# A change to a kernel

A Trainium2 kernel in Tile. Each change is traced through the code before it is run; then its result is given, and at the end why.

## The inputs

From the reference program:

~~~python
D_MODEL = 1024
BATCH = 1
SEQ = 1024
DEPTH = 2
N_MIXERS = 2
CONV_WIDTH = 3
HEAD_DIM = 64
N_Q_HEADS = D_MODEL // HEAD_DIM
N_KV_HEADS = 4
GROUP = N_Q_HEADS // N_KV_HEADS
WINDOW = 128
BLOCK = 128
D_FF = ((8 * D_MODEL // 3 + 255) // 256) * 256
QKV_WIDTH = (N_Q_HEADS + 2 * N_KV_HEADS) * HEAD_DIM
N_CONV_LAYERS = (DEPTH + 1) // 2
N_ATTN_LAYERS = DEPTH // 2
EPS = 1e-6
kernel_name = "hybrid_shortconv_swa_sink_alibi_swiglu"
_drawn_inputs = setup_inputs
def setup_inputs(seed: int = 0) -> dict:
    key = jax.random.key(seed)
    ks = jax.random.split(key, 14)
    f32 = jnp.float32
    d = D_MODEL
    def w(k, shape, fan_in):
        return jax.random.normal(k, shape, f32) * (fan_in ** -0.5)
    return {
        "x": jax.random.normal(ks[0], (BATCH, SEQ, d), f32),
        "conv_w_in": w(ks[1], (N_CONV_LAYERS, d, 3 * d), d),
        "conv_w": w(ks[2], (N_CONV_LAYERS, CONV_WIDTH, d), CONV_WIDTH),
        "conv_w_out": w(ks[3], (N_CONV_LAYERS, d, d), d),
        "attn_w_qkv": w(ks[4], (N_ATTN_LAYERS, d, QKV_WIDTH), d),
        "attn_q_gain": 1.0 + 0.05 * jax.random.normal(ks[5], (N_ATTN_LAYERS, HEAD_DIM), f32),
        "attn_k_gain": 1.0 + 0.05 * jax.random.normal(ks[6], (N_ATTN_LAYERS, HEAD_DIM), f32),
        "attn_sinks": 0.5 * jax.random.normal(ks[7], (N_ATTN_LAYERS, N_Q_HEADS), f32),
        "attn_w_o": w(ks[8], (N_ATTN_LAYERS, N_Q_HEADS * HEAD_DIM, d), N_Q_HEADS * HEAD_DIM),
        "norm_mixer": 1.0 + 0.05 * jax.random.normal(ks[9], (DEPTH, d), f32),
        "norm_ffn": 1.0 + 0.05 * jax.random.normal(ks[10], (DEPTH, d), f32),
        "ffn_w_gate_up": w(ks[11], (DEPTH, d, 2 * D_FF), d),
        "ffn_w_down": w(ks[12], (DEPTH, D_FF, d), D_FF),
    }
def setup_inputs(seed=0):
    import zlib
    import numpy as np
    out = dict(_drawn_inputs(seed))
    spreads = {}
    factors = {'attn_q_gain': 6.288, 'attn_k_gain': 6.275, 'attn_sinks': 200.0}
    for name, (base, spread) in spreads.items():
        noise = np.random.default_rng([zlib.crc32(name.encode()), seed]).standard_normal(out[name].shape)
        drawn = base * np.exp(spread * noise) if base else spread * noise
        out[name] = __import__('jax').numpy.asarray(drawn.astype(out[name].dtype))
    for name, factor in factors.items():
        out[name] = (out[name] * factor).astype(out[name].dtype)
    return out
~~~

## The kernel

This version passes the check below. Parts that the changes do not touch are left out, as marked.

~~~python
import heapq
from collections import deque
from contextlib import ExitStack
from types import SimpleNamespace
import concourse.bass as bass
import concourse.tile as tile
from concourse import mybir
from concourse._compat import with_exitstack
F32 = mybir.dt.float32
F32R = mybir.dt.float32r
AF = mybir.ActivationFunctionType
ALU = mybir.AluOpType
P = 128
D = 1024
T = 1024
NK = D // P
NB = T // P
HD = 64
NH = 16
# ... lines 20 to 24 left out
NKV = 4
SLOPES = [2.0 ** (-8.0 * (h + 1) / NH) for h in range(NH)]
QUAD = NH // NKV
# ... lines 28 to 33 left out
C_ID = C_ONES + 1
C_OWN = C_ID + P
# ... lines 36 to 41 left out
HALF = T // 2
# ... lines 43 to 45 left out
MM = 0.2265
LEAD = 13.0
@with_exitstack
def trunk_kernel(ctx: ExitStack, tc: tile.TileContext, xT, small, table, w_in, w_out, w_kv, w_q, w_o, w_gu, w_dn, out):
    nc = tc.nc
    sb = ctx.enter_context(tc.tile_pool(name="sb", bufs=1))
    pm = ctx.enter_context(tc.tile_pool(name="pm", bufs=1, space=bass.MemoryType.PSUM))
    dve, act, pool, pe = nc.vector, nc.scalar, nc.gpsimd, nc.tensor
    uid = [0]
    acc_tags = deque(f"acc{i}" for i in range(4))
    def slot(tag, shape=(P, D), dtype=F32, bufs=1):
        uid[0] += 1
# ... lines 58 to 68 stand in the diff
    class Weights:
        def __init__(self, tags=None):
            self.tags = tags
            self.raw = slot(tags[0]) if tags else slot("WR", bufs=2)
            self.hi = self.lo = None
        def alloc(self):
            if self.tags:
                self.hi, self.lo = (slot(t, dtype=F32R) for t in self.tags[1:])
                return
            self.hi = slot("WH", dtype=F32R, bufs=2)
            self.lo = slot("WL", dtype=F32R, bufs=2)
        def load(self, src, k0, n):
            c = slice(k0 * P, (k0 + n) * P)
            nc.sync.dma_start(self.raw[:, c].rearrange("p (k c) -> p k c", c=P), src)
        def load_pairs(self, src, k0, n):
            c = slice(k0 * P, (k0 + n) * P)
            p = slice(k0 // 2 * P, (k0 + n + 1) // 2 * P)
# ... lines 86 to 89 left out
        def split(self, k0, n, hi_eng, lo_eng):
            c = slice(k0 * P, (k0 + n) * P)
            if self.hi is None:
                self.alloc()
            if hi_eng is act:
                act.copy(self.hi[:, c], self.raw[:, c])
            else:
                hi_eng.tensor_copy(self.hi[:, c], self.raw[:, c])
            lo_eng.tensor_tensor(self.lo[:, c], self.raw[:, c], plain(self.hi)[:, c], ALU.subtract)
    def load_w(src, n, hi_eng=act, lo_eng=dve):
        w = Weights()
        w.load(src, 0, n)
        w.split(0, n, hi_eng, lo_eng)
        return w
    SPARE = ("P0", "P1")
    class Acc:
        def __init__(self, tags=("acc", "acc")):
            self.parts = [(bank(tags[h]), slice(h * 512, h * 512 + 512)) for h in range(len(tags))]
        def half(self, h):
            return self.parts[h][0]
    def product_step(ps, w, xs, k, first, last):
        wh = w.hi[:, k * P : (k + 1) * P]
        wl = w.lo[:, k * P : (k + 1) * P]
        for j in (0, 1):
            for h in (0, 1):
                c = slice(h * 512, h * 512 + 512)
                pe.matmul(ps.half(h), wh, xs[:, j, c], start=first and j == 0, stop=False)
            yield
        for h in (0, 1):
            c = slice(h * 512, h * 512 + 512)
            pe.matmul(ps.half(h), wl, xs[:, 0, c], start=False, stop=last)
        yield
    def product(ps, w, operands, n=None):
# ... lines 123 to 125 left out
    def product_by_halves(ps, w, operands, n, chunk):
        i = 0
        for k0 in range(0, n, chunk):
            for h in (0, 1):
                c = slice(h * 512, h * 512 + 512)
                if k0 == 0:
                    ps.parts.append((bank("acc"), c))
                for k in range(k0, k0 + chunk):
                    kc = slice(k * P, (k + 1) * P)
# ... lines 135 to 145 left out
    def run(gen):
        for _ in gen:
# ... lines 148 to 155 left out
    for tag in ("WR", "WH", "WL"):
        slot(tag, bufs=2)
# ... lines 158 to 163 left out
    ident = cst[:, C_ID : C_ID + P]
    ones = cst[:, C_ONES : C_ONES + 1]
    own = cst[:, C_OWN : C_OWN + P].bitcast(mybir.dt.int32)
    state = {}
    def finish_x(stage, m, first, hi_eng=act, ss_eng=pool, parts=1):
# ... lines 169 to 173 left out
        cs = [slice(i * D // parts, (i + 1) * D // parts) for i in range(parts)]
        for c in cs:
            if hi_eng is act:
                act.activation(xs[:, 0, c], X[m][:, c], AF.Copy, scale=g)
            else:
                hi_eng.tensor_scalar(xs[:, 0, c], X[m][:, c], g, None, ALU.mult)
        for c in cs:
            dve.scalar_tensor_tensor(xs[:, 1, c], X[m][:, c], g, plain(xs[:, 0, c]), ALU.mult, ALU.subtract)
        if first:
            state["ss"] = slot("G1")
            act.activation(state["ss"], X[m], AF.Square)
        else:
            sq = slot(("G2", "G11")[m % 2])
            act.activation(sq, X[m], AF.Square)
            ss_eng.tensor_tensor(state["ss"], state["ss"], sq, ALU.add)
    def rsqrt(y, m, shape):
        t = slot("rs_t", shape, bufs=2)
        act.activation(t, m, AF.Ln)
        act.activation(y, t, AF.Exp, scale=-0.5)
        dve.tensor_tensor(t, y, y, ALU.mult)
        dve.tensor_tensor(t, t, m, ALU.mult)
        dve.tensor_scalar(t, t, -0.5, 1.5, ALU.mult, ALU.add)
        dve.tensor_tensor(y, y, t, ALU.mult)
    def token_r():
        r = slot("r", (P, NB))
        m = slot("rs_m", (P, NB))
        for h in range(2):
            c = slice(h * 4, h * 4 + 4)
# ... lines 202 to 205 left out
    def token_mean(h, m):
        ps = bank("P3")
        ss = state["ss", h]
        for b in range(4):
            pe.matmul(ps[:, b : b + 1], ss[:, b * P : (b + 1) * P], ones, start=True, stop=True)
        dve.tensor_scalar(m, ps[:, 0:4], 1.0 / D, EPS, ALU.mult, ALU.add)
    def token_r_rows():
        ss = state["ss"]
        one = slot("s0", (P, P), F32R)
        dve.memset(plain(one), 1.0)
        hi, lo = slot("G3", dtype=F32R), slot("G4", dtype=F32R)
        m, t, rb = slot("G2"), slot("G5"), slot("G0")
        for h in range(2):
            c = slice(h * 512, h * 512 + 512)
            act.copy(hi[:, c], ss[:, c])
            dve.tensor_tensor(lo[:, c], ss[:, c], plain(hi)[:, c], ALU.subtract)
            ps = bank(("P2", "P3")[h])
            pe.matmul(ps, one, hi[:, c], start=True, stop=False)
            pe.matmul(ps, one, lo[:, c], start=False, stop=True)
            dve.tensor_scalar(m[:, c], ps, 1.0 / D, EPS, ALU.mult, ALU.add)
            act.activation(t[:, c], m[:, c], AF.Ln)
            act.activation(rb[:, c], t[:, c], AF.Exp, scale=-0.5)
            dve.tensor_tensor(t[:, c], rb[:, c], rb[:, c], ALU.mult)
            dve.scalar_tensor_tensor(t[:, c], t[:, c], -0.5, m[:, c], ALU.mult, ALU.mult)
            dve.scalar_tensor_tensor(rb[:, c], t[:, c], 1.5, rb[:, c], ALU.add, ALU.mult)
        return rb
    def add_x(m, ps):
        for src, c in ps.parts:
            dve.tensor_tensor(X[m][:, c], src, X[m][:, c], ALU.add)
    def residual_tile(src, operands, m):
        w = load_w(src, len(operands))
        ps = Acc()
# ... lines 238 to 242 left out
    def conv_layer():
# ... lines 244 to 253 left out
        def load_x(k, c=slice(0, D)):
# ... lines 255 to 257 left out
        dve.memset(plain(zero), 0.0)
        ps = bank("P3")
        for _ in range(WARM):
            pe.matmul(ps, zero[:, :P], zero, start=True, stop=True)
        load_x(0, slice(0, 512))
        load_b(0, 1)
        load_x(0, slice(512, D))
# ... lines 265 to 268 left out
        for k in range(NK):
# ... lines 270 to 275 left out
            if k < 2 or k % 2 == 0:
                n = 1 if k < 2 else 2
                for w in (wb, wx, wc):
                    w.split(k, n, act, dve)
# ... lines 280 to 286 left out
        for k in range(0, NK, 2):
            wc1.split(k, 2, act, dve)
        line = Line()
        at = line.at
        line.end = -2 * 18 * MM
        for k in (NK - 2, NK - 1):
            for ps, w in ((ps_b, wb), (ps_x, wx), (ps_c, wc)):
                line.work(6, run, product_step(ps, w, xs[k], k, False, k == NK - 1))
        rows = [None, None]
        r = {}
        def mean():
            ps = bank("P3")
            for b in range(NB):
                pe.matmul(ps[:, b : b + 1], state["ss"][:, b * P : (b + 1) * P], ones, start=True, stop=True)
            r["m"] = slot("rs_m", (P, NB))
            r["r"] = slot("r", (P, NB))
            dve.tensor_scalar(r["m"], ps[:, 0:NB], 1.0 / D, EPS, ALU.mult, ALU.add)
            rsqrt(r["r"], r["m"], (P, NB))
        def turn():
            for h in (0, 1):
                rows[h] = bank(("P2", "P3")[h])
                for b in range(4):
                    row = r["r"][:, 4 * h + b : 4 * h + b + 1]
                    pe.transpose(rows[h][:, b * P : (b + 1) * P], row.to_broadcast([P, P]), ident)
        at(-7.6, mean)
        at(-5.0, turn)
        tools = scheme(line, ["G0", "G3", "G6", "G7", "G1", "G2", "G4", "G5"])
# ... lines 314 to 340 left out
        kept = {name: tc.dram_tile((P, T), F32, name=f"in_{name}") for name in ("b0", "x0", "c0", "c1")}
        def keep(name, ps, tag, t):
            it = {}
            def copy(i):
                if not it:
                    it["x"] = slot(tag)
                act.copy(it["x"][:, halves[i]], ps.half(i))
            at(t, copy, 0)
            at(t + 0.05, copy, 1)
            at(t + 1.3, lambda: nc.sync.dma_start(kept[name], it["x"]))
        def scale(h, m):
            c = halves[h]
            g = cst[:, C_GAIN + m : C_GAIN + m + 1]
            dve.scalar_tensor_tensor(X[m][:, c], X[m][:, c], g, rows[h], ALU.mult, ALU.mult)
        T2 = {}
        def t_sum(out_, a, b):
            dve.tensor_tensor(out_(), a(), b(), ALU.subtract)
        def part(p, odd, h):
            return lambda: X[2 * p + odd][:, halves[h]]
        def t2(p):
            def get():
                if p // 2 not in T2:
                    T2[p // 2] = slot("WL", (P, 2, HALF), bufs=2)
# ... lines 364 to 368 left out
        for p in range(4):
            t = -3.2 + 1.4 * p
            at(t, scale, 0, 2 * p)
            put(0, p, part(p, 0, 0), t + 0.7)
            t = 10.0 + 1.5 * p
            at(t, scale, 0, 2 * p + 1)
            put(1, p, part(p, 1, 0), t + 0.7)
            t = 18.5 + 1.7 * p
            at(t, scale, 1, 2 * p + 1)
            put(6, p, part(p, 1, 1), t + 0.7)
            t = 27.0 + 3.4 * p
            at(t, scale, 1, 2 * p)
# ... lines 381 to 393 left out
        for _ in range(3 * NK):
            line.work(2, next, c1)
        keep("c1", ps_c1, "G9", line.end + 0.05)
        Y = {}
        sa_tags = ["G11", "G10", "G8", "G9", "G11", "G8", "G9", "G8", "G9", "G8"]
        def taps(j, h, u_of, t):
            w = [cst[:, C_CONV + i * NK + j : C_CONV + i * NK + j + 1] for i in range(NCONV)]
            c = halves[h]
            def first():
                if h == 0:
                    Y[j] = slot(f"X{j}")
                act.activation(Y[j][:, c], u_of()[:, c], AF.Copy, scale=w[2])
            def add(s):
                a = max(c.start, s)
                y = Y[j][:, a : c.stop]
                dve.scalar_tensor_tensor(y, u_of()[:, a - s : c.stop - s], w[2 - s], y, ALU.mult, ALU.add)
            at(t, first)
            at(t + 0.8, add, 1)
            at(t + 0.85, add, 2)
# ... lines 413 to 415 left out
        def unit_product(u, k, tag, direct):
# ... lines 417 to 433 left out
            t = line.end
            def sa(i):
                return units[u, "sa"][:, halves[i]]
            def add(x):
                dve.tensor_tensor(x(), get(), x(), ALU.add)
            s3 = lambda: units[u, "s3"]
            flat = lambda: units[u, "sa"]
            def c22():
                dve.tensor_tensor(s3(), units[u, "b"], s3(), ALU.add)
            if k == 0:
                def f():
                    units[u, "sa"] = slot(sa_tags[u])
                    act.copy(sa(0), get())
# ... lines 447 to 623 left out
    class Line:
# ... lines 625 to 629 left out
        def at(self, t, f, *args):
            self.n += 1
            heapq.heappush(self.heap, (t, self.n, f, args))
        def work(self, n, f, *args):
            self.parts.append((self.end, f, args))
            self.end += n * MM
        def until(self, t):
            while self.heap and self.heap[0][0] <= t + 1e-6:
                _, _, f, args = heapq.heappop(self.heap)
# ... lines 639 to 651 left out
    def weight_sums(dst, w1, w2, j0, n, raw_tag, sum_tag, line=None, t=0.0):
# ... lines 653 to 659 left out
        def add():
# ... lines 661 to 696 left out
        at = line.at
# ... lines 698 to 721 left out
        def split_granule(it, raw_of, n, room, t, lo_eng=dve):
# ... lines 723 to 784 left out
    def channel_mixer(layer, next_stage, src_of, operands, raw_tags, extra_tags, slots, line, lead_in):
        at = line.at
# ... lines 787 to 833 left out
        def tail_item(h, m, k0=0):
            c = slice(h * HALF, h * HALF + HALF)
            tail_part(h, m, range(k0, n_op))
            get = tails[h, m][1]
            t = line.end
            def square():
                if layer and h == 0 and m == 0:
                    units["sq"] = slot("A2", (P, 3, HALF))
                if m == 0:
                    state["ss", h] = units["sq"][:, 2] if layer and h == 0 else slot(f"s{h}", (P, HALF))
                    act.activation(state["ss", h], X[m][:, c], AF.Square)
# ... lines 845 to 850 left out
            at(t + 0.05, lambda: dve.tensor_tensor(X[m][:, c], get(), X[m][:, c], ALU.add))
            at(t + 0.8, square)
            at(t + 0.9, lambda: nc.gpsimd.dma_start(xres[m][:, c], X[m][:, c]))
            if m:
                at(t + 1.6, lambda: dve.tensor_tensor(state["ss", h], state["ss", h], units["sq", h, m], ALU.add))
        B, put = operands_of(line, slots)
        def half_chain(h, t):
            v = {}
            def mean():
                v["ps"] = bank("P3")
                ss = state["ss", h]
                for b in range(4):
                    pe.matmul(v["ps"][:, b : b + 1], ss[:, b * P : (b + 1) * P], ones, start=True, stop=True)
            def guess():
                v["m"] = slot("hr_m", (P, NB, 2), bufs=2)[:, 0:4, 0]
                v["r"] = slot("hr_t", (P, NB, 2), bufs=2)[:, 0:4, 0]
                dve.tensor_scalar(v["m"], v["ps"][:, 0:4], 1.0 / D, EPS, ALU.mult, ALU.add)
                rsqrt(v["r"], v["m"], (P, 4))
            def turn():
                units["rows", h] = bank("P2")
                for b in range(4):
                    row = v["r"][:, b : b + 1].to_broadcast([P, P])
                    pe.transpose(units["rows", h][:, b * P : (b + 1) * P], row, ident)
# ... lines 874 to 876 left out
        def scale(h, m):
            c = slice(h * HALF, h * HALF + HALF)
            g0 = C_GAIN + (1 if layer == 0 else 3) * NK
            g = cst[:, g0 + m : g0 + m + 1]
            dve.scalar_tensor_tensor(X[m][:, c], X[m][:, c], g, units["rows", h], ALU.mult, ALU.mult)
        first_items = lead_in(tail_part, tail_item)
        begin1 = line.end
# ... lines 884 to 921 left out
        for odd in (0, 1):
            if odd and whole:
                t = begin1 + 28.0
            for p in range(4):
                at(t, scale, 0, 2 * p + odd)
# ... lines 927 to 931 left out
        def t_lo(p):
            return X[2 * p][:, lo_half], X[2 * p][:, hi_half], X[2 * p + 1][:, lo_half], X[2 * p + 1][:, hi_half]
        def sum_t1(p):
            b11, b12, b21, b22 = t_lo(p)
            dve.tensor_tensor(b11, b12, b11, ALU.subtract)
        def sum_t2(p):
            if p % 2 == 0:
                T2[p // 2] = slot("WL", (P, 2, HALF), bufs=2)
            b11, b12, b21, b22 = t_lo(p)
            dve.tensor_tensor(T2[p // 2][:, p % 2], b22, b11, ALU.subtract)
        def sum_t3(p):
            b11, b12, b21, b22 = t_lo(p)
            dve.tensor_tensor(b12, b22, b12, ALU.subtract)
        def sum_t4(p):
            b11, b12, b21, b22 = t_lo(p)
            dve.tensor_tensor(b21, b21, T2[p // 2][:, p % 2], ALU.subtract)
        for p in range(4):
            at(t, scale, 1, 2 * p)
            at(t + 0.6, scale, 1, 2 * p + 1)
# ... lines 951 to 972 left out
        def unit_product(u, k, tag, direct):
# ... lines 974 to 977 left out
            if u < GROUP:
                srcs = {0: w_gu[layer, u][:, 0], 1: w_gu[layer, u][:, 1], 4: w_gu[layer, NF + u][:, 1]}
                if (k, u) in early:
                    it = early[k, u]
                    granule_work(it, 4, ops_of, 0, get, start, True)
                    if k < 2:
                        at(line.end, lambda: ring.append(it["tag"]))
# ... lines 985 to 994 left out
            t = line.end
# ... lines 996 to 998 left out
            if k == 0:
                def f():
                    units[u, "sa"] = slot(f"G{8 + u % 4}", (P, 2, HALF))
                    act.copy(sa(0), get())
                at(t + 0.05, f)
            if k == 1:
                at(t + 0.05, lambda: dve.tensor_tensor(sa(0), get(), sa(0), ALU.add))
                at(t + (unit + 0.7 if direct else 0.8), lambda: silu(sa(0)))
            if k == 2:
                at(t + 0.05, lambda: act.copy(sa(1), get()))
            def c22():
                dve.tensor_tensor(units[u, "s3"], units[u, "b"], units[u, "s3"], ALU.add)
            if k == 3:
                def f():
                    tag = f"s{u % 2}" if u not in (2, 3) else "X0" if u == 2 else "X2"
                    units[u, "s3"] = slot(tag, (P, HALF))
                    act.copy(units[u, "s3"], get())
# ... lines 1016 to 1028 left out
            if k == 6:
                at(t + 0.05, lambda: dve.tensor_tensor(sa(1), get(), sa(1), ALU.add))
                at(t + 0.8, lambda: silu(sa(1)))
                at(t + 1.6, lambda: dve.tensor_tensor(H[u][:, hi_half], units[u, "s3"], sa(1), ALU.mult))
                if u % 2:
# ... lines 1034 to 1036 left out
                    def f():
                        tt["a"], tt["b"] = slot("X5", (P, 2, HALF)), slot("X7", (P, 2, HALF))
                        he = H[u - 1]
                        dve.tensor_tensor(tt["b"][:, 1], he[:, hi_half], he[:, lo_half], ALU.subtract)
                        dve.tensor_tensor(tt["a"][:, 0], H[u][:, hi_half], tt["b"][:, 1], ALU.subtract)
                    def g():
                        dve.tensor_tensor(tt["a"][:, 1], H[u][:, hi_half], H[u - 1][:, hi_half], ALU.subtract)
                        dve.tensor_tensor(tt["b"][:, 0], H[u][:, lo_half], tt["a"][:, 0], ALU.subtract)
# ... lines 1045 to 1056 left out
        def unit_weights(u, t):
            it = {}
            def load1():
                units[u, "w1"] = slot("WR", (P, 2, 4 * P), bufs=2)
                nc.sync.dma_start(units[u, "w1"], w_gu[layer, u])
            def load2():
                units[u, "w2"] = slot("WH", (P, 2, 4 * P), bufs=2)
                nc.sync.dma_start(units[u, "w2"], w_gu[layer, NF + u])
            def first():
                a, b = (slot("WL", (P, 2, 4 * P), bufs=2) for _ in range(2))
# ... lines 1067 to 1081 left out
        def next_operand(m, h, t):
            c = slice(h * HALF, h * HALF + HALF)
            def hi():
# ... lines 1085 to 1087 left out
                act.activation(xs[m][:, 0, c], X[m][:, c], AF.Copy, scale=g)
            def lo():
                g = cst[:, C_GAIN + next_stage * NK + m : C_GAIN + next_stage * NK + m + 1]
                dve.scalar_tensor_tensor(xs[m][:, 1, c], X[m][:, c], g, plain(xs[m][:, 0, c]), ALU.mult, ALU.subtract)
            at(t, hi)
            at(t + 0.9, lo)
        def down_product(u, k, granules):
# ... lines 1095 to 1099 left out
            for g in granules:
                n = min(4, PAIRS - 4 * g)
                c = slice(4 * g * P, (4 * g + n) * P)
# ... lines 1103 to 1106 left out
            t = line.end
            m, h = {0: (m1, 0), 1: (m1, 0), 2: (m1, 1), 3: (m2, 1), 4: (m2, 0), 5: (m2, 1), 6: (m1, 1)}[k]
            c = slice(h * HALF, h * HALF + HALF)
            at(t + 0.05, lambda: dve.tensor_tensor(X[m][:, c], get(), X[m][:, c], ALU.add))
            if k in (0, 2, 3):
                return
            if next_stage is not None:
                at(t + 0.9, lambda: nc.sync.dma_start(xmid[m][:, c], X[m][:, c]))
            if next_stage is None:
# ... lines 1116 to 1118 left out
            def square():
                sq = slot(f"s{h}", (P, HALF)) if first else slot("WL", (P, HALF), bufs=2)
                act.activation(sq, X[m][:, c], AF.Square)
                if first:
                    state["ss", h] = sq
# ... lines 1124 to 1126 left out
            if not first:
                at(t + 1.6, lambda: dve.tensor_tensor(state["ss", h], state["ss", h], units["sq", k, u], ALU.add))
# ... lines 1129 to 1131 left out
        steady_begins = line.end
        steady(GROUP, 0)
        steady(GROUP, 1)
        begin = line.end + 7 * (NF - GROUP) * unit - 2 * unit
        for u in range(GROUP, NF):
            more = u + 1 < NF
            unit_weights(u, line.end)
# ... lines 1139 to 1194 left out
        assert abs(line.end - begin - GROUP * down) < 1e-3
        for k in range(1, KINDS):
            if k == KINDS - 1 and next_stage is not None:
                t = line.end
                for i, (m, h) in enumerate([(m, 0) for m in range(NK)] + [(m, 1) for m in range(1, NK, 2)]):
                    next_operand(m, h, t + 0.5 + 2.0 * i)
            for u in range(GROUP):
                down_product(u, k, [0, 1, 2])
        if layer == 0:
            for i in range(2 * GROUP):
                u = i // 2
                weight_sums(
                    first_sums[1][u], w_gu[1, u], w_gu[1, NF + u], 2 * (i % 2), 2, "WL", "WL", line, begin + 20.0 + 12.0 * i
                )
        return SimpleNamespace(xs=xs, ring=ring, begin=begin)
    def attention_layer(line, mixer):
# ... lines 1211 to 1218 stand in the diff
            act.preload_act_table_set("natural_log_exp_and_others")
            sinks = cst[:, C_SINK : C_SINK + NH]
            dve.tensor_scalar(sinks, sinks, -1.0, None, ALU.mult)
            state["qkg"] = slot("qkg", (P, 1))
            dve.scalar_tensor_tensor(
                state["qkg"], cst[:, C_QG : C_QG + 1], -1.0 / HD**0.5, cst[:, C_KG : C_KG + 1], ALU.mult, ALU.mult
            )
        at(end0 - 24.0, prepare)
        tok = {}
        def token_r(h):
            c = slice(h * 4, h * 4 + 4)
            if h == 0:
                tok["r"], tok["m"], tok["eps"] = slot("r", (P, NB)), slot("rs_m", (P, NB)), slot("eps_r", (P, NB))
            token_mean(h, tok["m"][:, c])
            rsqrt(tok["r"][:, c], tok["m"][:, c], (P, 4))
            dve.tensor_scalar(tok["eps"][:, c], tok["m"][:, c], EPS, None, ALU.mult)
        at(end0 - 9.0, token_r, 0)
        at(end0 + 4.5, token_r, 1)
        WKV, WQ = {}, {}
        raw = {}
        def load_kv(j):
            raw["kv", j] = slot(f"G{8 + j}", (P, 2, 2 * NKV * HD))
            nc.sync.dma_start(raw["kv", j], w_kv[:, 2 * j : 2 * j + 2, :])
        def split_kv(k):
            src = raw["kv", k // 2][:, k % 2]
            if k < 6:
                room = slot(("WR", "WH", "WL")[k // 2], (P, 2, 2 * NKV * HD), F32R, bufs=2)
            else:
                if k == 6:
                    raw["a2"] = slot("A2", (P, 2, 2, 2 * NKV * HD), F32R)
                room = raw["a2"][:, k - 6]
            WKV[k] = room
            return split_steps(room[:, 0], room[:, 1], src)
# ... lines 1252 to 1254 left out
        def split_q(k):
            if k < 4:
                room = slot(("A3", "A0", "A1", "A4")[k], (P, 2, D), F32R)
                WQ[k] = room[:, 0], room[:, 1]
            else:
                WQ[k] = tuple(slot(f"X{2 * (k - 4) + i}", dtype=F32R) for i in (0, 1))
            return split_steps(WQ[k][0], WQ[k][1], raw["q", k])
# ... lines 1262 to 1276 left out
        room = {}
        def load_table():
            room["T"] = slot("A5", (P, NH, P))
            nc.sync.dma_start(room["T"], table.rearrange("p (h c) -> p h c", c=P))
        at(end0 + 0.3, load_table)
        kv_ps, q_ps = {}, {}
        def piece(ps_of, b, k, w):
            def three():
                ps = ps_of()
                x = xs[k]
                t = slice(b * P, (b + 1) * P)
                hi, lo = w()
                pe.matmul(ps, x[:, 0, t], hi, start=k == 0, stop=False)
                pe.matmul(ps, x[:, 0, t], lo, start=False, stop=False)
                pe.matmul(ps, x[:, 1, t], hi, start=False, stop=k == NK - 1)
            line.work(3, three)
        def get_bank(d, key, tag):
            def get():
                if key not in d:
                    d[key] = bank(tag)
                return d[key]
# ... lines 1298 to 1319 stand in the diff
                room["side"] = slot("G11", (P, 2, QUAD * P))
            return room["side"][:, i]
        def kd_room():
            return side_room(0).rearrange("p (g e d) -> p g e d", e=2, d=HD)
        def scratch():
            return side_room(1)[:, 0 : NKV * HD].rearrange("p (g d) -> p g d", d=HD)
        def dv_room(b):
            if "dv" not in room:
                room["dv"] = slot("G10", (P, 2, NKV, 2, HD), F32R)
            return room["dv"][:, b % 2]
        def v_room(b):
            if "v" not in room:
                room["v"] = [slot(f"G{8 + i}", (P, 2, NKV, 2, HD), F32R) for i in (0, 1)]
            return room["v"][b % 4 // 2][:, b % 2]
        def kv_heads(b, h):
            return kv_ps[b][:, h * 256 : h * 256 + 256].rearrange("p (g d) -> p g d", d=HD)
        def kv_square(b):
            KV[b] = {}
            sq = KV[b]["sq"] = kv_heads(b, 1)
            act.activation(sq, kv_heads(b, 0), AF.Square)
        def kv_v_hi(b):
            act.activation(v_room(b)[:, :, 0, :], kv_heads(b, 1), AF.Copy, scale=tok["r"][:, b : b + 1])
        def kv_v_lo(b):
            v = v_room(b)
            dve.scalar_tensor_tensor(
                v[:, :, 1, :], kv_heads(b, 1), tok["r"][:, b : b + 1], plain(v[:, :, 0, :]), ALU.mult, ALU.subtract
            )
# ... lines 1347 to 1368 stand in the diff
        def key_hi(b, c):
            ps = KT[b, c][:, 0 : 2 * P].rearrange("p (g j) -> p g j", j=P)
            act.activation(key_rooms(c)[:, :, 0, b % 2, :], ps, AF.Copy, scale=state["qkg"])
        def key_lo(b, c):
            ps = KT.pop((b, c))[:, 0 : 2 * P].rearrange("p (g j) -> p g j", j=P)
            kz = key_rooms(c)
            dve.scalar_tensor_tensor(
                kz[:, :, 1, b % 2, :], ps, state["qkg"], plain(kz[:, :, 0, b % 2, :]), ALU.mult, ALU.subtract
            )
        def dv_sum(b):
            d, v, w = scratch(), plain(v_room(b)), plain(v_room(b - 1))
            pool.tensor_tensor(d, v[:, :, 0, :], w[:, :, 0, :], ALU.subtract)
            pool.tensor_tensor(d, d, v[:, :, 1, :], ALU.add)
            pool.tensor_tensor(d, d, w[:, :, 1, :], ALU.subtract)
        def dv_hi(b):
            act.copy(dv_room(b)[:, :, 0, :], scratch())
        def dv_lo(b):
            d = dv_room(b)
            pool.tensor_tensor(d[:, :, 1, :], scratch(), plain(d)[:, :, 0, :], ALU.subtract)
        QC, Q = {}, {}
        def q_heads(m):
            return q_ps[m].rearrange("p (h d) -> p h d", d=HD)
        def q_square(m):
            QC[m] = {"x": slot("s0", (P, 8, HD))}
            act.activation(QC[m]["x"], q_heads(m), AF.Square)
# ... lines 1394 to 1424 stand in the diff
            n, g = u // 2, u % 2
            return n // 2, n % 2, g
        def e_room(u):
            if "E" not in room:
                room["E"] = slot("G2", (P, D + 16))[:, 0 : 2 * QUAD * (P + 1)].rearrange(
                    "p (i h c) -> p i h c", i=2, h=QUAD
                )
            return room["E"][:, u % 2]
# ... lines 1433 to 1461 stand in the diff
            pool.tensor_copy(e_room(u)[:, :, P], cst[:, h : h + QUAD])
        def blank(u):
            e = e_room(u)[:, :, 0:P]
            pool.affine_select(e, e, [[0, QUAD], [-1, P]], ALU.is_ge, -MASKED, 0, 1)
        def least(u):
            S[u]["mx"] = slot("at_x", (P, QUAD), bufs=2)
            dve.tensor_reduce(S[u]["mx"], e_room(u), mybir.AxisListType.X, ALU.min)
        def exponents(u):
            den = S[u]["den"] = slot("at_d", (P, QUAD), bufs=2)
            e = e_room(u)
            for i in range(QUAD):
                act.activation(
                    e[:, i], e[:, i], AF.Exp, bias=S[u]["mx"][:, i : i + 1], scale=-1.0, accum_out=den[:, i : i + 1]
                )
        def inverse(u):
            dve.reciprocal(S[u]["den"], S[u]["den"])
        def normal(u):
            e = e_room(u)[:, :, 0:P]
            pool.tensor_tensor(e, e, S[u]["den"].unsqueeze(2).to_broadcast([P, QUAD, P]), ALU.mult)
        def turn(u):
            ps = S[u]["pt"] = bank(pt_tag)
            e = e_room(u)
            for i in range(QUAD):
                pe.transpose(ps[:, i * P : (i + 1) * P], e[:, i, 0:P], ident)
        def turn_rooms():
            if "PT" not in room:
                room["PT"] = [slot(f"G{i}", (P, 2, QUAD * P), F32R) for i in (0, 1)]
            return room["PT"]
        def turn_hi(u):
            act.copy(turn_rooms()[0][:, 0], S[u]["pt"])
        def turn_lo(u):
            t = turn_rooms()[0]
            dve.tensor_tensor(t[:, 1], S[u]["pt"], plain(t[:, 0]), ALU.subtract)
        def select(u, e):
            w, o = turn_rooms()
            pool.affine_select(
                o[:, e].rearrange("p (h c) -> p h c", c=P),
                w[:, e].rearrange("p (h c) -> p h c", c=P),
                [[0, QUAD], [1, P]],
# ... lines 1501 to 1505 left out
        def values(u):
# ... lines 1507 to 1509 left out
            ps = S[u]["pv"] = bank(pv_tag)
# ... lines 1511 to 1515 left out
        def o_room(n):
            if n % 2 == 0:
                if "o" not in room:
                    room["o"] = slot("s1", (P, QUAD * P))
                return room["o"]
            return side_room(1)
        def o_rows(u):
            g = u % 2
            return o_room(u // 2)[g * HD : (g + 1) * HD, :]
        def o_copy(u):
            act.copy(o_rows(u), S[u]["pv"][0:HD, :])
        def o_add(u):
            o = o_rows(u)
            dve.tensor_tensor(o, S[u]["pv"][HD:P, :], o, ALU.add)
            del S[u]
# ... lines 1531 to 1533 left out
        def o_hi(n):
            for i in range(QUAD):
                act.copy(o_at(n, i, 0), o_room(n)[:, i * P : (i + 1) * P])
        def o_lo(n):
            for i in range(QUAD):
                pool.tensor_tensor(o_at(n, i, 1), o_room(n)[:, i * P : (i + 1) * P], plain(o_at(n, i, 0)), ALU.subtract)
        def lead_in(tail_part, tail_item):
            for k in range(NK):
                for b in (0, 1):
                    kv_piece(b, k)
            t = line.end
            for b in (0, 1):
                d = t + (-0.6, 0.1)[b]
                at(d, kv_v_hi, b)
# ... lines 1548 to 1564 stand in the diff
                q_piece(0, k)
            quick(0, line.end)
            def turn_keys(b, c, t_hi, t_lo):
# ... lines 1568 to 1587 stand in the diff
                if n + 2 < 16:
                    first += [(q_piece, n + 2, k) for k in range(4, 8)]
                if n < 12:
                    b = n // 2 + 2
                    first += [(kv_piece, b, 4 * (n % 2) + k) for k in (0, 1)]
                    second += [(kv_piece, b, 4 * (n % 2) + k) for k in (2, 3)]
                if n + 3 < 16:
                    second += [(q_piece, n + 3, k) for k in range(4)]
                fill += [first, second]
            tails = [(m, k) for m in range(NK) for k in range(NK)]
            tails.reverse()
            def tail_piece():
# ... lines 1600 to 1607 left out
            def unit(u, last):
                s = line.end
                begins.append(s)
                n, g = u // 2, u % 2
                b, c = n // 2, n % 2
                todo = deque(fill[u] if u < NU else [])
                def next_piece():
                    if todo:
                        f, *args = todo.popleft()
                        f(*args)
                    elif u >= NU:
                        tail_piece()
                if u < NU:
# ... lines 1621 to 1686 stand in the diff
                    at(s + 3.5, dv_sum, b + 1)
                    at(s + 8.0, dv_hi, b + 1)
                    at(s + 8.4, dv_lo, b + 1)
            def load_again(m):
                X[m] = slot(f"X{m}")
                nc.sync.dma_start(X[m], xmid[m])
            for u in range(NU + 2):
                if u == 27:
                    for m in range(NK):
                        at(line.end + 0.6 * m, load_again, m)
                unit(u, u == NU + 1)
            while tails:
# ... lines 1699 to 1732 left out
def _small(inp):
    import numpy as np
    f = np.float32
    def cols(v):
        return v.reshape(-1, P).T
# ... lines 1738 to 1756 left out
def _layout(inp):
    import numpy as np
    qkv = inp["attn_w_qkv"][0].reshape(NK, P, -1).transpose(1, 0, 2)
    o_rows = np.arange(NH * HD).reshape(2, 2, QUAD, HD).transpose(0, 2, 1, 3).reshape(-1)
    return {
        "xT": np.ascontiguousarray(inp["x"][0].T),
# ... lines 1763 to 1766 left out
        "w_kv": np.ascontiguousarray(qkv[:, :, NH * HD :]),
        "w_q": np.ascontiguousarray(qkv[:, :, : NH * HD]),
# ... lines 1769 to 1773 left out
def kernel(**inputs):
# ... lines 1775 to 1783 left out
    args.append(nc.dram_tensor("out_0", (D, T), F32, kind="ExternalOutput").ap())
# ... lines 1785 to 1787 left out
    return np.ascontiguousarray(r.results[0]["out_0"].T)[None]
~~~

## The check

Each version is built for the chip and then run in the instruction-level simulator with its race detector on. The run must end, and the outputs must be finite and agree with the reference within bounds. A version can fail by a data race, a semaphore race, a deadlock, NaN or inf, wrong values, a read of memory that it has not written, or a refusal by the build. The simulator fills memory that was never written with NaN and refuses most reads of bytes that still belong to an earlier tile. Tile gives a tile its slot at its first write; tiles of one tag take their slots in the order in which the code first writes them, while other ready work may be reordered; a deadlock over slots is found when the kernel is built.

## Change 1, to the kernel above

~~~diff
--- before.py
+++ after.py
@@ -58,11 +58,14 @@
         return sb.tile(list(shape), dtype, tag=tag, name=f"{tag}_{uid[0]}", bufs=bufs)
     def pair_slot(tag):
         return slot(tag, (P, 2, D), F32R)
+    twin = pm.tile([P, 2, 512], F32, tag="acc01", name="acc01", bufs=1)
     def bank(tag):
         uid[0] += 1
         if tag == "acc":
             tag = acc_tags[0]
             acc_tags.rotate(-1)
+        if tag in ("acc0", "acc1"):
+            return twin[:, int(tag[3])]
         return pm.tile([P, 512], F32, tag=tag, name=f"{tag}_{uid[0]}", bufs=1)
     def plain(ap):
         return ap.bitcast(F32)
@@ -1211,8 +1214,7 @@
         at = line.at
         xs = mixer.xs
         end0 = line.end
-        sc_tags = [acc_tags[0], acc_tags[1]]
-        pt_tag, pv_tag = acc_tags[2], acc_tags[3]
+        pt_tag, pv_tag = "acc2", "acc3"
         small_mm = 0.42
         small_turn = 0.42
         def prepare():
@@ -1298,22 +1300,24 @@
             return get
         def kv_piece(b, k):
             piece(get_bank(kv_ps, b, f"P{b % 2}"), b, k, lambda: (WKV[k][:, 0], WKV[k][:, 1]))
+        def q_tag(m):
+            return f"P{m // 2 % 2}" if m % 2 else "P2"
         def q_piece(m, k):
             c = slice((m % 2) * HALF, (m % 2 + 1) * HALF)
-            piece(get_bank(q_ps, m, f"P{m // 2 % 2}" if m % 2 else "P2"), m // 2, k, lambda: (WQ[k][0][:, c], WQ[k][1][:, c]))
+            piece(get_bank(q_ps, m, q_tag(m)), m // 2, k, lambda: (WQ[k][0][:, c], WQ[k][1][:, c]))
         def mean_rows(d, b, n):
             d["m"] = slot("at_m", (P, 8), bufs=2)[:, 0:n]
-            dve.tensor_scalar(d["m"], d["ss"], 1.0 / HD, tok["eps"][:, b : b + 1], ALU.mult, ALU.add)
-        def log_rows(d, n):
+            pool.tensor_scalar(d["m"], d["ss"], 1.0 / HD, tok["eps"][:, b : b + 1], ALU.mult, ALU.add)
+        def guess_rows(d, b, n):
             d["y"] = slot("at_y", (P, 8), bufs=2)[:, 0:n]
-            act.activation(d["y"], d["m"], AF.Ln)
-        def guess_rows(d):
+            act.activation(d["y"], d["ss"], AF.Ln, scale=1.0 / HD, bias=tok["eps"][:, b : b + 1])
             act.activation(d["y"], d["y"], AF.Exp, scale=-0.5)
         def newton_rows(d, n):
             t = slot("at_t", (P, 8), bufs=2)[:, 0:n]
-            dve.tensor_tensor(t, d["y"], d["y"], ALU.mult)
-            dve.scalar_tensor_tensor(t, t, -0.5, d["m"], ALU.mult, ALU.mult)
-            dve.scalar_tensor_tensor(d["y"], t, 1.5, d["y"], ALU.add, ALU.mult)
+            pool.tensor_tensor(t, d["y"], d["y"], ALU.mult)
+            pool.tensor_tensor(t, t, d["m"], ALU.mult)
+            pool.tensor_scalar(t, t, -0.5, 1.5, ALU.mult, ALU.add)
+            pool.tensor_tensor(d["y"], d["y"], t, ALU.mult)
         KV = {}
         def side_room(i):
             if "side" not in room:
@@ -1347,22 +1351,25 @@
         def kv_sum(b):
             KV[b]["ss"] = slot("at_s", (P, 8), bufs=2)[:, 0:NKV]
             dve.tensor_reduce(KV[b]["ss"], KV[b]["sq"], mybir.AxisListType.X, ALU.add)
+        def kv_mean(b):
             mean_rows(KV[b], b, NKV)
         def kv_guess(b):
-            log_rows(KV[b], NKV)
-            guess_rows(KV[b])
+            guess_rows(KV[b], b, NKV)
+        def kv_newton(b):
+            newton_rows(KV[b], NKV)
         def kv_scale(b):
-            newton_rows(KV[b], NKV)
             y = KV[b]["y"].unsqueeze(2).to_broadcast([P, NKV, HD])
-            for e in (0, 1):
-                dve.tensor_tensor(kd_room()[:, :, e, :], kv_heads(b, 0), y, ALU.mult)
+            dve.tensor_tensor(kd_room()[:, :, 0, :], kv_heads(b, 0), y, ALU.mult)
+        def kv_twice(b):
+            act.copy(kd_room()[:, :, 1, :], kd_room()[:, :, 0, :])
         def key_rooms(c):
             if "kz" not in room:
                 room["kz"] = [slot(f"G{6 + i}", (P, 2, 2, 2, P), F32R) for i in (0, 1)]
             return room["kz"][c]
         KT = {}
         def key_turn(b, c):
-            ps = KT[b, c] = bank(pv_tag if b == 0 and c else "P3")
+            n = 2 * b + c - 2
+            ps = KT[b, c] = bank(q_tag(n + 1) if n >= 0 else ("P3", pv_tag)[c])
             for g in (0, 1):
                 k = kd_room()[:, 2 * c + g].rearrange("p e d -> p (e d)")
                 pe.transpose(ps[:, g * P : (g + 1) * P], k, ident)
@@ -1394,31 +1401,28 @@
         def q_sum(m):
             QC[m]["ss"] = slot("at_s", (P, 8), bufs=2)
             dve.tensor_reduce(QC[m]["ss"], QC[m]["x"], mybir.AxisListType.X, ALU.add)
+        def q_mean(m):
             mean_rows(QC[m], m // 2, 8)
         def q_guess(m):
-            log_rows(QC[m], 8)
-            guess_rows(QC[m])
+            guess_rows(QC[m], m // 2, 8)
         def q_newton(m):
             newton_rows(QC[m], 8)
         def q_scale(m):
             QC[m]["q"] = slot("s0", (P, 8, HD))
             dve.tensor_tensor(QC[m]["q"], q_heads(m), QC[m]["y"].unsqueeze(2).to_broadcast([P, 8, HD]), ALU.mult)
-        def q_hi(m):
-            QC[m]["split"] = slot("G3", (P, 8, 2, HD))
-            QC[m]["r"] = QC[m]["split"].bitcast(F32R)
-            act.copy(QC[m]["r"][:, :, 0, :], QC[m]["q"])
-        def q_lo(m):
-            s = QC[m]["split"]
-            pool.tensor_tensor(s[:, :, 1, :], QC[m]["q"], s[:, :, 0, :], ALU.subtract)
-        def q_turn(m, g):
-            ps = QC[m]["ps"] = bank(pt_tag if m == 0 and g else "P3")
-            s = QC[m]["split"]
+        def q_turn(m):
+            ps = QC[m]["ps"] = bank("P3")
             for i in range(QUAD):
-                pe.transpose(ps[:, i * P : (i + 1) * P], s[:, QUAD * g + i].rearrange("p e d -> p (e d)"), ident)
-        def q_keep(m, g):
-            if g == 0:
+                q = QC[m]["q"][:, 2 * i : 2 * i + 2].rearrange("p e d -> p (e d)")
+                pe.transpose(ps[:, i * P : (i + 1) * P], q, ident)
+        def q_hi(m, e):
+            if e == 0:
                 Q[m] = slot(f"G{4 + m % 2}", (P, 2, QUAD * P), F32R)
-            act.copy(Q[m][:, g], QC[m]["ps"])
+            rows = slice(e * HD, (e + 1) * HD)
+            act.copy(Q[m][rows, e], QC[m]["ps"][rows])
+        def q_lo(m, e):
+            rows, rest = slice(e * HD, (e + 1) * HD), slice((1 - e) * HD, (2 - e) * HD)
+            dve.tensor_tensor(Q[m][rest, e], QC[m]["ps"][rows], plain(Q[m])[rows, e], ALU.subtract)
         S = {}
         NU = 2 * 2 * NB
         def parts(u):
@@ -1433,29 +1437,28 @@
         def scores(u):
             b, c, g = parts(u)
             kz = key_rooms(c)[:, g]
-            S[u] = {"ps": [bank(t) for t in sc_tags]}
+            S[u] = {}
             for i in range(QUAD):
-                q = Q[2 * b + c][:, g, i * P : (i + 1) * P]
-                ps = S[u]["ps"][i // 2][:, (i % 2) * 256 : (i % 2) * 256 + 256]
+                j = 2 * g + i // 2
+                q = Q[2 * b + c][:, i % 2, j * P : (j + 1) * P]
+                ps = twin[:, i // 2, (i % 2) * 256 : (i % 2) * 256 + 256]
                 for e in (0, 1):
                     k = kz[:, e].rearrange("p s j -> p (s j)")
                     if b == 0:
                         ps, k = ps[:, 0:P], k[:, 0:P]
                     pe.matmul(ps, q, k, start=e == 0, stop=e == 1)
-        def logits(u, j):
+        def logits(u):
             b, _, _ = parts(u)
-            ps = S[u]["ps"][j].rearrange("p (i s c) -> p i s c", i=2, s=2)
-            own_, prev = ps[:, :, b % 2, :], ps[:, :, (b + 1) % 2, :]
-            return own_, prev
-        def merge(u, j):
-            o, p = logits(u, j)
-            dve.copy_predicated(p, own.unsqueeze(1).to_broadcast([P, 2, P]), o)
-        def bias(u, j):
+            ps = twin.rearrange("p k (i s c) -> p (k i) s c", i=2, s=2)
+            return ps[:, :, b % 2, :], ps[:, :, (b + 1) % 2, :]
+        def merge(u):
+            o, p = logits(u)
+            dve.copy_predicated(p, own.unsqueeze(1).to_broadcast([P, QUAD, P]), o)
+        def bias(u):
             b, c, g = parts(u)
-            o, p = logits(u, j)
-            h = 8 * c + QUAD * g + 2 * j
-            e = e_room(u)
-            dve.tensor_tensor(e[:, 2 * j : 2 * j + 2, 0:P], o if b == 0 else p, room["T"][:, h : h + 2, :], ALU.add)
+            o, p = logits(u)
+            h = 8 * c + QUAD * g
+            dve.tensor_tensor(e_room(u)[:, :, 0:P], o if b == 0 else p, room["T"][:, h : h + QUAD, :], ALU.add)
         def sink(u):
             _, c, g = parts(u)
             h = C_SINK + 8 * c + QUAD * g
@@ -1548,17 +1551,19 @@
                 at(d + 0.5, kv_v_lo, b)
                 at(d + 1.0, kv_square, b)
                 at(d + 1.5, kv_sum, b)
+                at(d + 2.0, kv_mean, b)
                 at(d + 2.2, kv_guess, b)
-                at(d + (2.9, 8.2)[b], kv_scale, b)
+                at(d + 2.7, kv_newton, b)
+                at(d + (3.7, 8.2)[b], kv_scale, b)
+                at(d + (4.2, 8.7)[b], kv_twice, b)
             def quick(m, t):
                 for d, f in (
                     (0.05, q_square),
                     (0.7, q_sum),
-                    (1.6, q_guess),
-                    (2.3, q_newton),
+                    (1.4, q_mean),
+                    (1.5, q_guess),
+                    (2.0, q_newton),
                     (3.1, q_scale),
-                    (3.9, q_hi),
-                    (4.6, q_lo),
                 ):
                     at(t + d, f, m)
             for k in range(NK):
@@ -1568,20 +1573,21 @@
                 line.work(2 * small_turn, key_turn, b, c)
                 at(t_hi if t_hi is not None else line.end + 0.05, key_hi, b, c)
                 at(t_lo if t_lo is not None else line.end + 0.5, key_lo, b, c)
-            def turn_query(m, g, t=None):
-                line.work(4 * small_turn, q_turn, m, g)
-                at(line.end + 0.05 if t is None else t, q_keep, m, g)
+            def turn_query(m, t_hi, t_lo):
+                line.work(4 * small_turn, q_turn, m)
+                for e in (0, 1):
+                    at(t_hi[e], q_hi, m, e)
+                    at(t_lo[e], q_lo, m, e)
             for k in range(NK):
                 q_piece(1, k)
-                if k in (1, 2):
-                    turn_keys(0, k - 1, None, None)
+                if k == 2:
+                    turn_keys(0, 0, None, None)
+                    turn_keys(0, 1, None, None)
             quick(1, line.end)
-            q_piece(2, 0)
-            q_piece(2, 1)
-            turn_query(0, 0)
-            q_piece(2, 2)
-            q_piece(2, 3)
-            turn_query(0, 1)
+            t = line.end
+            turn_query(0, (t + 0.55, t + 1.15), (t + 1.2, t + 1.9))
+            for k in range(4):
+                q_piece(2, k)
             fill = []
             for n in range(16):
                 first, second = [], []
@@ -1621,66 +1627,67 @@
                     line.work(8 * (small_mm + (0.12 if b else 0.0)), scores, u)
                     e = line.end
                     at(s + 0.3, sink, u)
-                    for j in (0, 1):
-                        if b:
-                            at(e + 0.05 + 0.85 * j, merge, u, j)
-                        at(e + 0.5 + 0.85 * j, bias, u, j)
+                    if b:
+                        at(e + 0.05, merge, u)
+                    at(e + 0.75, bias, u)
                     if b == 0:
-                        at(e + 1.5, blank, u)
-                    at(e + 1.8, least, u)
-                    at(e + 2.65, exponents, u)
-                    at(e + 4.75, inverse, u)
-                    at(e + 5.0, normal, u)
-                    if g == 0:
-                        kb = (b, 1) if c == 0 else (b + 1, 0)
-                        if 0 < kb[0] < NB:
-                            turn_keys(*kb, e + 0.3, e + 2.4)
+                        at(e + 1.0, blank, u)
+                    at(e + 1.5, least, u)
+                    at(e + 3.0, exponents, u)
+                    at(e + 5.1, inverse, u)
+                    at(e + 5.2, normal, u)
                 if 0 <= u - 2 < NU:
                     pb = (u - 2) // 4
                     line.work(4 if pb else 2, values, u - 2)
                     at(line.end + 0.05, o_copy, u - 2)
-                    at(max(line.end + 0.7, s + 3.6), o_add, u - 2)
+                    at(max(line.end + 0.7, s + 3.3), o_add, u - 2)
                     if g == 1:
-                        at(s + 6.95, o_hi, n - 1)
-                        at(s + 7.9, o_lo, n - 1)
+                        at(s + 6.7, o_hi, n - 1)
+                        at(s + 7.6, o_lo, n - 1)
                 for _ in range(3 if u == NU else 1):
                     next_piece()
                 if 0 <= u - 1 < NU:
                     line.work(4 * small_turn, turn, u - 1)
                     at(line.end + 0.05, turn_hi, u - 1)
-                    at(max(line.end + 0.7, s + 4.2), turn_lo, u - 1)
+                    at(max(line.end + 0.7, s + 4.0), turn_lo, u - 1)
                     if u - 1 >= 4:
                         at(line.end + 0.75, select, u - 1, 0)
-                        at(max(line.end + 1.4, s + 4.95), select, u - 1, 1)
+                        at(max(line.end + 1.4, s + 4.75), select, u - 1, 1)
                 if u >= NU:
                     for _ in range(6):
                         next_piece()
                     return
-                for i in range(5):
+                if g == 0:
+                    kb = (b, 1) if c == 0 else (b + 1, 0)
+                    if 0 < kb[0] < NB:
+                        turn_keys(*kb, s + 3.7, s + 4.7)
+                    if n + 1 < 16:
+                        turn_query(n + 1, (s + 6.2, s + 6.8), (s + 6.9, s + 6.5 + 3.2))
+                for _ in range(5):
                     next_piece()
-                    if i == (1 if g == 0 else 0) and n + 1 < 16:
-                        turn_query(n + 1, g, s + 5.8)
                 if n + 2 < 16 and g == 0:
                     m = n + 2
                     for d, f in (
-                        (5.75, q_square),
-                        (6.35, q_sum),
-                        (7.2, q_guess),
-                        (6.8 + 3.4, q_newton),
-                        (6.8 + 5.2, q_scale),
-                        (6.8 + 6.2, q_hi),
-                        (6.8 + 7.3, q_lo),
+                        (5.9, q_square),
+                        (6.6, q_sum),
+                        (7.3, q_mean),
+                        (7.35, q_guess),
+                        (8.0, q_newton),
+                        (6.5 + 5.0, q_scale),
                     ):
                         at(s + d, f, m)
                 if g == 1 and n < 12 and n % 2:
                     kb = n // 2 + 2
                     for d, f in (
-                        (3.57, kv_v_hi),
-                        (5.0, kv_v_lo),
+                        (3.55, kv_v_hi),
+                        (4.9, kv_v_lo),
                         (6.0, kv_square),
-                        (6.5, kv_sum),
-                        (7.2, kv_guess),
-                        (6.8 + 3.5, kv_scale),
+                        (6.4, kv_sum),
+                        (7.0, kv_mean),
+                        (7.1, kv_guess),
+                        (7.6, kv_newton),
+                        (6.5 + 5.2, kv_scale),
+                        (6.5 + 6.2, kv_twice),
                     ):
                         at(s + d, f, kb)
                 if g == 0 and c == 1 and b + 1 < NB:
~~~

### Trace

1. The diff, hunk by hunk.
 - `bank`: a permanent PSUM tile `twin` (P,2,512), tag `acc01`, two banks; the names `acc0` and `acc1` return its halves.
 - `attention_layer`: `sc_tags` goes; `pt_tag, pv_tag = "acc2", "acc3"`.
 - `q_tag(m)` names the bank of q product m. `mean_rows` and `newton_rows` move to `pool`; `guess_rows` takes Ln from `ss` with a pointer bias.
 - Key side: `kv_mean`, `kv_newton` and `kv_twice` are separate; `key_turn` takes bank `q_tag(n + 1)` with `n = 2 * b + c - 2`, or P3/acc3 at the start.
 - Query side: the transpose comes before the hi/lo split; G3 is dropped; `Q[m]` is indexed by head parity.
 - `scores`, `logits`, `merge` and `bias` work on both halves of `twin`.
 - Lead-in and unit schedule: new times, and `turn_query` once per n.

2. PSUM space: acc01 takes two banks, and acc2, acc3, P0, P1, P2 and P3 take six. Eight in all, each half of `twin` being exactly 2 KiB. `bank("acc")` still rotates over four names. Code that passed `ps` to matmul or sliced it now gets an AP of (P,512), the same shape. Closed for space.

3. Does the fixed naming acc2/acc3 clash with the rotation? The number of `bank("acc")` calls before attention cannot be counted, since those lines are left out. Left open, without weight.

4. Small-row arithmetic on `pool`. `d["m"]`, `d["ss"]`, `d["y"]` and `tok["eps"]` are all SBUF slots, so the rule that GpSimd cannot touch PSUM is kept. Ln: before, it took `ss/HD + eps`; now the activation computes `scale * in + bias` with the same terms, and `tok["eps"]` is written by `token_r` before. `newton_rows` gives y·(1.5 − 0.5·y²·m), the same formula. Closed.

5. Query layout. `q_turn` transposes heads 2i and 2i+1 together, so rows e·64 onward, column block i, hold head 2i+e. `q_hi` writes `Q[m][rows, e]`; `q_lo` writes the other 64 rows from `ps[rows]` minus `plain(Q[m])[rows, e]`. Both inputs start at the same partition; one is PSUM and one SBUF, so there is one PSUM tensor input only. All 128 rows of each `Q[m][:, e]` are written, by the two together. `scores`, head i of group g: `j = 2 * g + i // 2` and parity `i % 2`, so head 2j + i%2 = 4g + i. For g=1, i=3: j=3, parity 1, head 7. The key operand repeats the 64 dims in both halves, so exchanging hi and lo rows is harmless. Closed.

6. `scores` outputs: i=0..3 go to `twin[:, i // 2, (i % 2)*256 ...]`, each inside one bank, and each group is finished before the next begins in that bank. `logits` merges `(k i)` with strides 512 and 256: element strides of k=512 and i=256 with two i, so it flattens to stride 256, count 4. Table slice `h : h + QUAD` matches. Closed.

7. Bank of each key transpose. In unit n, g=0: `kb = (b, 1) if c == 0 else (b + 1, 0)`, so 2·kb[0]+kb[1] = n+1. Inside `key_turn` the local n is then (n+1)−2 = n−1, and the bank is `q_tag(n)`, with n the running unit index. Is that bank free at that place?

8. First trip in the loop. n=0 gives kb=(0,1), excluded by `0 < kb[0]`. n=1 (u=2, b=0, c=1) gives kb=(1,0): local n = 0, bank `q_tag(1)` = `P{1 // 2 % 2}` = P0. Who holds P0? `kv_piece(b, k)` uses `P{b % 2}`, and the fill for n=0 has b=2: `(kv_piece, b, 4 * (n % 2) + k)` for k=0,1 in unit 0 and 2,3 in unit 1. So `kv_ps[2]` was allocated and first written in P0 in unit 0. Its pieces 4 and 5 are in fill[2], at the end of that six-entry list, and 6 and 7 in fill[3].

9. Order inside unit 2: one `next_piece()` between values and turn, then `turn_keys(*kb, ...)`, then five `next_piece()`. The list is q_piece(3, 4..7), then kv_piece(2,4), kv_piece(2,5). So `key_turn(1, 0)` asks for a new tile of tag P0 while `kv_ps[2]` has only k=0..3 accumulated. P0 is not part of `twin`; `bank` makes a fresh tile with `bufs=1`, so its first write must await the release of `kv_ps[2]`.

10. Could reordering save it, by running the rest of `kv_ps[2]` before the transpose? The release needs every accessor of `kv_ps[2]`, the last being `kv_scale(2)`, which reads `kv_heads(b, 0)`. That is queued in unit 3 (n=1, g=1) at s + 6.5 + 5.2, which falls in unit 4. It writes `kd_room()[:, :, 0, :]`, in the single tile `room["side"]` (tag G11). `key_turn(1, 0)` reads `kd_room()[:, 2 * c + g]`, the keys of block 1, and comes earlier in program order. So `kv_scale(2)` must wait for that read.

11. The cycle: `key_turn(1, 0)` waits for the P0 slot; the slot waits for `kv_scale(2)`; `kv_scale(2)` waits for `key_turn(1, 0)` to have read `kd_room`. No reordering breaks it, since one edge is the tag order and the other a write after a read. Is the tag order certain? `kv_ps[2]` is written first in unit 0 and `KT[1, 0]` in unit 2, so yes.

12. A middle trip for comparison: n=2, kb=(1,1), bank `q_tag(2)` = P2. `q_piece(4, 0..3)` is in fill[3], already opening `q_ps[4]` in P2, with 4..7 still to come in fill[4]. Again the bank is occupied. The bank just vacated would be that of q product n+1, scaled in the previous n at s+11.5; at n=1 that is P2, at n=2 it is P1. The index is off by one.

13. s0: `q_square(n+2)` at s+5.9 comes after `q_turn(n+1)` near s+3 has been issued, and `q_scale` reuses s0 after `q_sum`. Closed. The side room half 1 shared by `scratch` and `o_room` is tracked by accesses. Nothing further is needed.

14. Weighing: the P0 cycle of steps 8 to 11 lies in printed lines and holds on every schedule; the open rotation of step 3 ranks below it and would be the same kind of failure. The layout changes are sound. The forecast is that the build finds a deadlock over PSUM slots, first at `key_turn(1, 0)` in P0.

Verdict before the run: it deadlocks (chance of passing: 4 in 100).

### Result

The version deadlocked.

~~~text
DeadlockException: Deadlock detected!
Tile WR_1475_9869 (needed by I-9870, InstDMACopy from kernel.py::85) is waiting for a slot of tag 'WR' of pool 'sb' (bufs=2); all of that tag's slots are held by WR_1180_7764, WR_1181_7777.
Tile P0_1271_8294 (needed by I-8295, InstMatmult from kernel.py::1375) is waiting for a slot of tag 'P0' of pool 'pm' (bufs=1); all of that tag's slots are held by P0_1253_8186.
If the tiles on a line above must be live at the same time, raise bufs= for their tag or give some of them another tag.
  line 1792, in kernel: with tile.TileContext(nc) as tc:
~~~

## Trying a fix

Steps 8 to 12 found this fault. `P0_1271_8294` is `KT[1, 0]`, opened for the transpose at kernel line 1375; `P0_1253_8186` is `kv_ps[2]`. The WR line is likely the knock-on: later weights wait behind two WR tiles still in use. The repair is the bank just vacated, `q_tag(n + 2)`.

~~~diff
--- before.py
+++ after.py
@@ -1370,5 +1370,5 @@
         def key_turn(b, c):
             n = 2 * b + c - 2
-            ps = KT[b, c] = bank(q_tag(n + 1) if n >= 0 else ("P3", pv_tag)[c])
+            ps = KT[b, c] = bank(q_tag(n + 2) if n >= 0 else ("P3", pv_tag)[c])
             for g in (0, 1):
                 k = kd_room()[:, 2 * c + g].rearrange("p e d -> p (e d)")
~~~

In unit u, with `n = u // 2`, the key transpose takes the bank of q product n + 1, already scaled. Unit 2 uses P2 before `q_piece(4, 0)` opens it; unit 4 uses P1 before `kv_piece(3, 0)`; unit 6 uses P2; unit 8 uses P0 before `kv_piece(4, 0)`. The pattern repeats, and no bank is added. The main remaining risk is the unprinted count of `acc` rotations, which may set a tail product against the fixed `acc2` and `acc3`. Chance of passing: 80 in 100.

The patched version passed the check.

The run confirms that the key transposes build and pass with the new index; the patched version was not run on a chip. The patch cures the fault, keeps the layout, the `twin` tile and the use of vacated banks, and gives up no part of the change. The WR reading rested partly on left-out lines. The rotation doubt in the forecast did not show in the check. The clash of step 12 had no run of its own.

## Why change 1 failed

A tag with one slot takes a new tile only after every access to the old one, and tiles of one tag are first written in code order. Here `kv_ps[2]` holds P0 until `kv_scale(2)` has read it, and `kv_scale(2)` overwrites the part of `kd_room()` that `key_turn(1, 0)` must read first, so the two wait for each other. Before the change `key_turn` used P3, and in the lead-in once `pv_tag`, never a bank in which `kv_piece` or `q_piece` accumulates. A bank of the rotation P0, P1 and P2 can serve the transpose where no access that the tile before it still needs depends on the transpose. The patched index meets this by taking the bank between the scaling of the product before and the opening of the next.

On a chip. The build stops while the instructions are being ordered, so no program exists and nothing reaches a chip.

The trace in hindsight. Steps 8 to 11 decided it and hold. Step 7 has the right bank but calls `n` the running unit index; the unit index is `u`, and `n` is `u // 2`. Recounted: `fill[0]` has six entries and unit 0 takes six, so `kv_ps[2]` is open by then; its pieces 4 and 5 end `fill[2]`, and 6 and 7 lie in `fill[3]`. The second clash, step 12 (P2 at n=2, with `q_ps[4]` open), was not run on its own; the patched version uses `q_tag(3)` = P1 there and lacks it. Step 3 rested on left-out lines; the patched version keeps `acc2` and `acc3` and passes, so that doubt is settled for this check. The space sum of step 2 and the layout checks of steps 5 and 6 also stand in the patched version.

To carry over. When a change moves a short-lived PSUM tile onto a rotating single-slot tag, work out the tag with real indices for the first trips and list which tile holds it then and what its last reader waits for. An index one too low can pick a bank whose next accumulation is already open.
